# A change to a kernel

A Trainium2 kernel in raw Bass. Each change is traced through the code before it is run; then its result is given, and at the end why.

## The inputs

From the reference program:

~~~python
D_MODEL = 1024
BATCH = 1
SEQ = 512
DEPTH = 1
LRU_WIDTH = 1024
LRU_BLOCKS = 16
LRU_BLOCK_W = LRU_WIDTH // LRU_BLOCKS
CONV_WIDTH = 4
LRU_C = 8.0
HEAD_DIM = 64
N_Q_HEADS = 16
N_KV_HEADS = 4
Q_PER_KV = N_Q_HEADS // N_KV_HEADS
ATTN_WIDTH = N_Q_HEADS * HEAD_DIM
KV_WIDTH = N_KV_HEADS * HEAD_DIM
WINDOW = 128
BLOCK = 128
ROPE_THETA = 10000.0
D_FF = 2816
MACARON_SCALE = 0.5
NORM_EPS = 1e-6
MASK_VALUE = -1e30
IN_WIDTH = 2 * LRU_WIDTH + ATTN_WIDTH + 2 * KV_WIDTH + 2 * D_MODEL
IN_SPLITS = (
    LRU_WIDTH,
    2 * LRU_WIDTH,
    2 * LRU_WIDTH + ATTN_WIDTH,
    2 * LRU_WIDTH + ATTN_WIDTH + KV_WIDTH,
    2 * LRU_WIDTH + ATTN_WIDTH + 2 * KV_WIDTH,
    2 * LRU_WIDTH + ATTN_WIDTH + 2 * KV_WIDTH + D_MODEL,
)
DEPTH_2 = 2
GRID_W = 64
CTX_LEN = 256
N_EVEN = (DEPTH_2 + 1) // 2
N_ODD = DEPTH_2 // 2
EPS = 1e-6
FOURIER_GROUPS = 4
FOURIER_GROUP_DIM = 128
FOURIER_WIDTH = FOURIER_GROUPS * FOURIER_GROUP_DIM
CONV_GROUPS = 4
CONV_WIDTH_2 = 512
CONV_K = 3
def setup_inputs(seed=0):
    out = dict(first_inputs(seed))
    for name, value in second_inputs(seed + 1).items():
        if name != "x":
            out[name + "_2"] = value
    return out
def setup_inputs(seed=0):
    import zlib
    import numpy as np
    out = dict(_drawn_inputs(seed))
    spreads = {}
    factors = {'lru_b_a': 8.0,
     'lru_b_x': 8.0,
     'attn_sinks': 4.373,
     'ffn2_post_g': 2.977,
     'ctx_2': 4.66,
     'b_mod_2': 4.467,
     'norm_mix_g_2': 6.726,
     'norm_ffn_g_2': 35.295,
     'q_norm_g_2': 64.0,
     'k_norm_g_2': 64.0,
     'sink_logit_2': 8.0,
     'b_router_g_2': 64.0,
     'b_router_e_2': 64.0}
    for name, (base, spread) in spreads.items():
        noise = np.random.default_rng([zlib.crc32(name.encode()), seed]).standard_normal(out[name].shape)
        drawn = base * np.exp(spread * noise) if base else spread * noise
        out[name] = __import__('jax').numpy.asarray(drawn.astype(out[name].dtype))
    for name, factor in factors.items():
        out[name] = (out[name] * factor).astype(out[name].dtype)
    return out
~~~

## The kernel

This version passes the check below. Parts that the changes do not touch are left out, as marked.

~~~python
from contextlib import ExitStack
import numpy as np
import concourse.bass as bass
from concourse import mybir
F32 = mybir.dt.float32
F32R = mybir.dt.float32r
I32 = mybir.dt.int32
U32 = mybir.dt.uint32
ACT = mybir.ActivationFunctionType
ALU = mybir.AluOpType
AX = mybir.AxisListType
P = 128
D = 1024
KT = D // P
S = 512
C = 256
SC = S + C
# ... lines 18 to 23 left out
NE = 32
NG = 4
EF = 512
MB = 64
NBMAX = -(-2 * SC // MB) + NE
TABW = NBMAX + 1
# ... lines 30 to 37 left out
XBR, QT, KV, VT, GA, GATE, GL, PL, PA, OUT1 = 0, 8, 16, 18, 20, 28, 36, 44, 52, 60
# ... lines 39 to 61 left out
    rounds, loads, plan, at = 1, 0, {}, {"w": 0, "d": 0}
# ... lines 63 to 72 left out
CONSTS = [("ident", 128), ("ones", 128), ("swap1", 128), ("swap2", 128), ("headsum", 128), ("before", 128),
          ("mask1", 256), ("mask2", 384), ("eps", 1), ("half", 1), ("gdesc", NG), ("edesc", NE), ("head", 4 * P), ("of_head", 32), ("tri_lt", NE), ("tri_le", NE), ("count", max(TABW, MB)), ("spread", MB), ("tok", 2 * TT), ("thr", 16)]
DFT = [("cs_d", 2 * P), ("c_ctx", 2 * C), ("s_ctx", 2 * C), ("c_lat", 4 * S), ("s_lat", 4 * S)]
def offsets(fields):
    at, out = 0, {}
# ... lines 78 to 84 left out
def program(nc, d):
    ctx = ExitStack()
    with ctx:
        def sb(name, shape, dt=F32):
            return ctx.enter_context(nc.sbuf_tensor(name, shape, dt))
        def sem(name):
            return ctx.enter_context(nc.semaphore(name))
# ... lines 92 to 102 left out
        w_low = [sb(f"w_low{s}", [P, SLOT], F32R) for s in range(2)]
        u_split = sb("u_split", [P, KT * SC], F32R)
        u_high = u_split[:, 0:KT * S].rearrange("p (k t) -> p k t", k=KT)
        u_low = sb("u_low", [P, KT, S], F32R)
        w_high = sb("w_high", [P, 2, PIECE], F32R)
        act_high = sb("act_high", [P, FT, S], F32R)
        act_low = sb("act_low", [P, FT, S], F32R)
        sb("big_rest", [P, BIG - 2 * FT * S])
        tabs_split = sb("tabs_split", [P, 4, S], F32R)
        cxt = cxt_s[:, :].rearrange("p (k t) -> p k t", k=KT)
        lat = sb("lat", [P, KT, S])
        vecs = sb("vecs", [P, VEC_N])
        consts = sb("consts", [P, CONST_N])
        mod = sb("mod", [P, 2, 6, KT, 2])
        amod = sb("amod", [P, 2, 2, 2, KT])
        half_g = sb("half_g", [P, 2, KT])
        lam8 = sb("lam8", [P, 8, KT])
        small = sb("small", [P, 96])
        rs = sb("rs", [P, SC])
        tmp = sb("tmp", [P, 4, S])
# ... lines 123 to 184 left out
        ac = part(24 * SC, [TT, 2 * P])
        u2_low = u_split[:, :].rearrange("p (k t) -> p k t", k=KT)
        y_at = 16 * SC - FT * S
        y_low = flat[1][:, y_at:y_at + KT * SC].rearrange("p (k t) -> p k t", k=KT)
        u2_high = y_low
        y_high = flat[0][:, 0:KT * SC].rearrange("p (k t) -> p k t", k=KT)
        ring_at = 24 * SC - FT * S, FT * S - PIECE
        assert TT * 2 * P >= PIECE and 24 * SC + TT * 2 * P + DFT_AT["c_lat"][0] <= FT * S + ring_at[1]
        even_ring = [flat[1][:, a:a + PIECE] for a in ring_at]
        ffn_ring = [w_high[:, h, :] for h in range(2)]
        dft = part(24 * SC + TT * 2 * P, [DFT_AT["c_lat"][0]])
        csd = dft[:, 0:2 * P]
        c_ctx = dft[:, 2 * P:2 * P + 2 * C].rearrange("p (l t) -> p l t", l=2)
        s_ctx = dft[:, 2 * P + 2 * C:2 * P + 4 * C].rearrange("p (l t) -> p l t", l=2)
        c_lat = ar_f[:, 0:4 * S].rearrange("p (l t) -> p l t", l=4)
        s_lat = tmp[:, :, :]
        sq_out = part(m0_at + 2 * D, [KT, S])
        assert att2 <= FT * S and KT * SC <= ring_at[0]
        h_high, h_low = flat[1][:, 0:KT * SC].rearrange("p (k t) -> p k t", k=KT), u2_low
        wslot = [part(2048 * c, [2048]) for c in range(6)]
        wside = [v[:, 0:2048] for v in slot] + [ar_f[:, c * 2048:(c + 1) * 2048] for c in range(2)] + \
            [v[:, :, :].rearrange("p a t -> p (a t)") for v in (tabs, tmp)]
        m0 = 6 * 2048
        xg = part(m0, [D])
        xT = part(m0 + D, [KT, MB])
        hsil = part(m0 + D + EF, [EF])
        hmul = part(m0 + 2 * D, [EF])
        hT = part(m0 + 2 * D + EF, [EF // P, MB])
        ysb = part(m0 + 2 * D + EF + 256, [D])
        scal = part(m0 + 3 * D + 256 + EF, [12, TT])
        third_at = m0 + 3 * D + 256 + EF + 12 * TT
        wthird = [ar_u[:, c * 2048:(c + 1) * 2048] for c in (0, 2, 1)] + [part(third_at + c * 2048, [2048]) for c in range(3)]
        wsets = [wslot, wside, wthird]
        rotated = 10
        assert m0 == m0_at
        yrows = [[part((2 * t + x) * D, [D]) for x in range(2)] for t in range(TT)]
        row_bufs = [xg] + [part(third_at + n * D, [D]) for n in range(2)] + [part(m0 + D, [D])]
        rt = third_at + 2 * D
        lg = part(rt, [TT, ROUTE])
        lgT = part(m0 + D, [SC])
        ge = part(rt + 216, [TT, NG])
        gsel = part(rt + 240, [TT, NG])
        ecand = part(rt + 264, [TT, NE])
        elog = part(rt + 456, [TT, NE])
        oh = [part(rt + 648 + 192 * n, [TT, NE]) for n in range(2)]
        choices = part(rt + 648, [2, TT, NE])
        both = part(rt + 1032, [TT, NE])
        picked = part(rt + 1032, [2, TT, NE])
        rank = part(rt + 1224, [TT, NE])
        over = part(rt + 1416, [TT, NE])
        wr = part(rt + 1608, [KT, ROUTE])
        nbb = part(rt + 1968, [P])
        cmpb = part(rt + 2096, [TABW + 1])
        col = part(rt + 2096 + TABW + 1, [8])
        pos_f = part(rt + 2200, [2, 2, TT])
        place = part(rt + 2200 + 4 * TT, [2, TT])
        at_place = part(m0 + D, [2 * TT, P])
        in_block = part(m0 + D + 2 * TT * P, [2 * TT, TABW])
        used, tab_f = (part(rt + 2200 + 6 * TT + TABW * n, [TABW]) for n in range(2))
        tab_u = sb("tab_u", [P, TABW], U32)
        out_u = sb("out_u", [P, TABW], U32)
        idx_u = sb("idx_u", [P, 1], U32)
        put_u = sb("put_u", [P, 1], U32)
        exp_i = sb("exp_i", [1, TABW + 2], I32)
        two_banks = [ctx.enter_context(nc.psum_tensor(f"bank{2 * i}_{2 * i + 1}", [P, 1024], F32)) for i in range(2)]
        bank = [two_banks[i // 2][:, (i % 2) * 512:(i % 2 + 1) * 512] for i in range(4)]
        bank += [ctx.enter_context(nc.psum_tensor(f"bank{i}", [P, 512], F32)) for i in range(4, 8)]
        loaded, vecs_loaded, x_loaded = sem("loaded"), sem("vecs_loaded"), [sem(f"x_loaded{n}") for n in range(4)]
        small_loaded, dft_loaded = sem("small_loaded"), sem("dft_loaded")
        wload = [sem(f"wload{s}") for s in range(2)]
        full = [sem(f"full{j}") for j in range(4)]
        free = [sem(f"free{j}") for j in range(4)]
        phase_done = sem("phase_done")
        mod_load = [sem(f"mod_load{h}") for h in range(2)]
        mod_done, crow_loaded, crow_ready, tabs_loaded = (sem(n) for n in ("mod_done", "crow_loaded", "crow_ready", "tabs_loaded"))
        an_ready, lat_ready, vh_ready, v_ready = (sem(n) for n in ("an_ready", "lat_ready", "vh_ready", "v_ready"))
        sqk_ready, pair_ready, pair_summed = (sem(n) for n in ("sqk_ready", "pair_ready", "pair_summed"))
        sqd_ready, acc_ready = (sem(n) for n in ("sqd_ready", "acc_ready"))
        silu_ready, scaled_ready = sem("silu_ready"), sem("scaled_ready")
        sq_ready, ssum_ready, std_ready, u_ready = (sem(n) for n in ("sq_ready", "ssum_ready", "std_ready", "u_ready"))
        cond_ready, cxt_loaded, csq_ready = sem("cond_ready"), sem("cxt_loaded"), sem("csq_ready")
        wh_ready, wh_used, wl_ready = sem("wh_ready"), sem("wh_used"), sem("wl_ready")
        mh_ready, mu_ready, mx_ready = (sem(n) for n in ("mh_ready", "mu_ready", "mx_ready"))
        un_ready, ah_ready, act_ready = (sem(n) for n in ("un_ready", "ah_ready", "act_ready"))
        xc_ready, roped = sem("xc_ready"), sem("roped")
        lin_full, lin_free = sem("lin_full"), sem("lin_free")
        gx_ready, decay_ready, msq_ready, mult_ready = (sem(n) for n in ("gx_ready", "decay_ready", "msq_ready", "mult_ready"))
        rcol_full, rcol_ready = sem("rcol_full"), sem("rcol_ready")
        gate_ready = sem("gate_ready")
        rope_full, rope_free = sem("rope_full"), sem("rope_free")
        qsq_ready, qsum_full, qstd_ready, qn_ready = (sem(n) for n in ("qsq_ready", "qsum_full", "qstd_ready", "qn_ready"))
        qrec_ready, qspread_full = sem("qrec_ready"), sem("qspread_full")
        s_full, s_evac, max_ready = (sem(n) for n in ("s_full", "s_evac", "max_ready"))
        exp_ready, t_full, t_evac = (sem(n) for n in ("exp_ready", "t_full", "t_evac"))
        rec_ready, rec_full, rec_copied, o_full, o_evac = (sem(n) for n in ("rec_ready", "rec_full", "rec_copied", "o_full", "o_evac"))
        ac_full, ac_ready, dft_full = (sem(n) for n in ("ac_full", "ac_ready", "dft_full"))
        mrg_ready = sem("mrg_ready")
        routing = {n: sem(n) for n in ("lg_full", "lg_copied", "exps_in", "exps", "routed", "route_sums", "expert", "table",
                                       "xt_tr", "xt_cp", "xt_out", "y_last", "got0", "got1", "sum_ready", "sum_tr", "sum_read")}
        moe = [routing | {n: sem(f"{n}_{l}") for n in
                          ("gathered", "xt_full", "xt_ready", "gate_full",
                           "up_full", "sg_ready", "h_ready", "htp_full", "ht_ready", "y_ready", "y_written",
                           "w2_done")} for l in range(2)]
        mload = [[sem(f"mload{g}_{l}") for g in range(3)] for l in range(2)]
        sload = [[sem(f"sload{g}_{l}") for g in range(3)] for l in range(2)]
        tload = [sem(f"tload{g}") for g in range(3)]
        mdone = [[sem(f"mdone{c}_{l}") for c in range(2)] for l in range(2)]
        stored = sem("stored")
        block = ctx.enter_context(nc.Block())
        TILES_OF = [TT, LT]
        GROUP = (0, 1, 0, 1, 2, 2)
        def loads(l, b, g):
            if b % 3 == 0:
                return mload[l][g], 32 * (b // 3 + 2)
            if b % 3 == 1:
                return sload[l][g], 32 * (b // 3 + 2)
            return tload[g], 32 * ((rotated // 3) * l + b // 3 + 1)
        ROUTED = "onehot", "nblk", "cmp"
        ROUTE_SUMS = "logits", "counts", "ranks", "starts", "exp_row", "tab_full"
        def routed(l, step):
            return (len(ROUTED) + 2 * TT) * l + ROUTED.index(step) + 1
        def placed(l, n):
            return (len(ROUTED) + 2 * TT) * l + len(ROUTED) + n
        def route_sum(l, step):
            return len(ROUTE_SUMS) * l + ROUTE_SUMS.index(step) + 1
        EARLY_ROWS = 4
        class Phase:
            def __init__(self, eng):
                self.eng, self.n = eng, 0
            def end(self):
                self.n += 1
                self.eng.drain().then_inc(phase_done, 1)
                self.eng.wait_ge(phase_done, 4 * self.n)
        UNITS = 4 * KT
        Y_ORDER = [0, 4, 5, 1, 6, 7, 2, 3]
        R_EO, L_EO, W_EO = plan["even_out"][0], plan["even_out"][1], PIECES_BEFORE["even_out"]
        HALVES = [slice(h * PIECE, (h + 1) * PIECE) for h in range(2)]
        def in_ring(p):
            return flat[0][:, FT * S - (4 - p) * PIECE:FT * S - (3 - p) * PIECE] if p in (2, 3) else even_ring[p % 2]
        R_EI, L_EI, W_EI = plan["even_in"][0], plan["even_in"][1], PIECES_BEFORE["even_in"]
        STREAMS = (0, 0, S), (1, S, C)
        def out_ring(p):
            return hx[:, 0:PIECE] if p == 0 else even_ring[p % 2]
        def unit(second, U):
            n, kv, i = U // 8, U // 4 % 2, U % 4
            lo, hi = max(n - 1, 0), (min(n + 1, LT - 1) if second else n) + 1
            return 4 * kv + i, n, kv, lo, hi, (lo - n + 1) * P, hi - lo + (2 if second else 0)
        def turned(second, U, g=0):
            return (UNITS if second else 0) + sum(-(-2 * unit(second, u)[6] // 4) for u in range(U)) + g
        HEAD_TILES = [kt2[:, x, a:b] for x in range(2) for a, b in ((0, S), (S, SC))] + [qt2[:, x, :] for x in range(KT)]
        ROTATED = [0, 2] + list(range(4, 4 + KT))
        NORMS = f[0:8, 4:7, :]
        R_QKV, L_QKV, W_QKV = plan["qkv"][0], plan["qkv"][1], PIECES_BEFORE["qkv"]
        SQ_DONE = 2 * KT
        def width(T):
            return HEAD_TILES[T].shape[1]
        def qkv_ring(p):
            return flat[1][:, KT * SC + p % 4 * PIECE:KT * SC + (p % 4 + 1) * PIECE]
        def ffn_piece(q):
            if q < 4 * GU_ROUNDS:
                j = q % 4
                return j // 2, slice((j % 2) * PIECE, (j % 2 + 1) * PIECE), q % 4
            T, p = divmod(q - 4 * GU_ROUNDS, DOWN_PIECES)
            return T % 2, slice(p * PIECE, min((p + 1) * PIECE, SLOT)), q % 4
        def ring_of(p):
            return p if p < 4 else p % 2
        def piece_at(p):
            return p % 4 // 2, slice((p % 2) * PIECE, (p % 2 + 1) * PIECE)
        R_MIX, W_MIX = plan["mixer"][0], PIECES_BEFORE["mixer"]
        ATT_STEPS = 3 * (UNITS + 3)
# ... lines 355 to 366 left out
        def _(sp):
# ... lines 368 to 373 left out
            def stream(name, its, first=0):
                r0, l0, c0 = plan[name]
                with sp.Fori(first, its) as i:
                    for s in range(2):
                        sp.wait_ge(full[2 * s + 1], r0 + i)
                        sp.dma_start(slot[s][:, 0:CHUNK],
                                     d["w"][bass.ds(c0 + 2 * i + s, 1)].rearrange("a p n -> (a p) n")).then_inc(wload[s], 16)
            def stream_down(name):
                r0, l0, c0 = plan[name]
                with sp.Fori(0, 2) as i:
                    for t in range(4):
# ... lines 385 to 389 left out
                        sp.dma_start(slot[s][:, :],
                                     d["wd"][bass.ds(c0 + 4 * i + t, 1)].rearrange("a p n -> (a p) n")).then_inc(wload[s], 16)
            def stream_paired(name, its):
                r0, l0, c0 = plan[name]
                with sp.Fori(0, its) as i:
                    for s in range(2):
# ... lines 396 to 398 left out
                        sp.dma_start(slot[s][:, 0:CHUNK],
                                     d["w"][bass.ds(c0 + 2 * i + s, 1)].rearrange("a p n -> (a p) n")).then_inc(wload[s], 16)
            def stream_experts(l):
# ... lines 402 to 406 left out
                def load(c, e, n=0, wanted=None):
                    dst = wsets[n][c].rearrange("p (k f) -> p k f", k=4 if c < 4 else 2)
                    src = (w1, w3, w2)[c // 2][bass.ds(e + l * NE, 1), c % 2].rearrange("e p k f -> (e p) k f")
                    sp.dma_start(dst, src, cond=wanted).then_inc((mload[l], sload[l], tload)[n][GROUP[c]], 16)
                def block_of(b, done, n=0):
                    e = sp.value_load(exp_i[0:1, bass.ds(b, 1)], min_val=0, max_val=NE - 1)
# ... lines 413 to 438 left out
                last = sp.value_load(exp_i[0:1, TABW:TABW + 1], min_val=15, max_val=NBMAX - 1)
                pairs = sp.value_load(exp_i[0:1, TABW + 1:TABW + 2], min_val=2, max_val=NBMAX // 2 - rotated // 2)
# ... lines 441 to 458 left out
                for b in range(3, rotated):
                    block_of(b, b - 2, b % 3)
                block_of(rotated, rotated - 2, 1)
                block_of(rotated + 1, rotated, 0)
                with sp.Fori(1, pairs) as i:
                    block_of(2 * i + rotated, 2 * i + rotated - 1, 1)
                    block_of(2 * i + rotated + 1, 2 * i + rotated, 0)
                with sp.Fori(2 * pairs + rotated, last + 1) as b:
                    block_of(b, b, 1)
                sp.wait_ge(q["gate_full"], last + 1)
# ... lines 469 to 482 left out
            for t in range(LT):
                sp.wait_ge(moe[1]["sum_read"], TT + t + 1)
                sp.dma_start(d["out"][:, :, t * P:(t + 1) * P], lat[:, :, t * P:(t + 1) * P]).then_inc(stored, 16)
            sp.wait_ge(stored, 16 * LT)
        @block.tensor
        def _(pe):
            phase = Phase(pe)
            norms = [0]
            def split_products(out, piece, low, high, ready, first, last, free_piece=True, low_ready=None):
                n = len(high)
                for k in range(n):
                    if ready:
                        ready(k)
# ... lines 496 to 501 left out
                for k in range(n):
                    mm = nc.tensor.matmul(out, piece[1][k], high[k], start=False, stop=(last and k == n - 1))
# ... lines 504 to 512 left out
            def opening(J, r0, w0, piece):
# ... lines 514 to 518 left out
                for k in range(KT):
                    pe.wait_ge(v_ready, KT * J + k + 1)
                    last = k == KT - 1
                    for j in range(3):
# ... lines 523 to 525 left out
                        if last:
                            mm.then_inc(wh_used, 1)
                        if j < 2:
                            mm = nc.tensor.matmul(bank[j][:, :], wl[k], uh[k], start=False, stop=last)
                            if last:
# ... lines 531 to 539 left out
            def gate_up(n, J):
# ... lines 541 to 552 left out
                with pe.Fori(1, GU_ROUNDS) as i:
                    for j in range(4):
                        tile(j, w0 + j + 1 + i * 4, r0 + i)
            def split_round(name, i, w0, parts, ready, rings=ffn_ring, js=range(4)):
                r0, _, _ = plan[name]
                for j in js:
# ... lines 559 to 562 left out
                    split_products(bank[j][:, :], piece, *parts[j], ready[j], True, True).then_inc(full[j], 1)
            def split_dense(name, its, w0, parts, ready, rings=ffn_ring):
                with pe.Fori(0, its) as i:
                    split_round(name, i, w0, parts, ready, rings)
            def down(n):
                r0, _, _ = plan[f"down{n}"]
                w0 = PIECES_BEFORE[n]
                with pe.Fori(0, 2) as i:
# ... lines 571 to 589 left out
            def both_opening(w0, r0, ring, high, low0):
# ... lines 591 to 593 left out
                for k in range(KT):
                    pe.wait_ge(mu_ready, low0 + k + 1)
                    at, first, last = slice(k * P, (k + 1) * P), k == 0, k == KT - 1
                    for h in range(2):
# ... lines 598 to 600 left out
                        if last:
                            mm.then_inc(wh_used, 1)
                        for st, a, n in STREAMS:
                            mm = nc.tensor.matmul(bank[2 * h + st][:, 0:n], w_low[0][:, HALVES[h]][:, at], high[:, k, a:a + n],
                                                  start=False, stop=last)
                            if last:
# ... lines 607 to 692 left out
            def moe_layer(l):
# ... lines 694 to 705 left out
                def rows(t):
# ... lines 707 to 711 left out
                for t in range(EARLY_ROWS):
                    rows(t)
# ... lines 714 to 718 left out
                nc.tensor.matmul(bank[3][:, 0:nt * NE], const("before"), flat_both, start=True, stop=False)
# ... lines 720 to 727 left out
                for t in range(EARLY_ROWS, nt):
                    rows(t)
# ... lines 730 to 736 left out
                lo, hi = slice(0, MB), slice(MB, 2 * MB)
                def spread_x(b, part, fetched):
                    pe.wait_ge(q["gathered"], 16 * fetched)
                    nc.tensor.matmul(bank[2][:, 0:MB], xg[part, 0:D:KT], ident[part, part], start=True, stop=True)
                    for k in range(1, KT):
                        tr = nc.tensor.transpose(bank[2][:, k * MB:(k + 1) * MB], xg[part, k:D:KT], ident[part, part])
# ... lines 743 to 763 left out
                def out(b, held, first=False):
                    w, landed = held
                    pe.wait_ge(q["ht_ready"], b + 1)
                    if not first:
                        pe.wait_ge(q["y_ready"], b)
# ... lines 769 to 776 left out
                def spread_h(b):
                    pe.wait_ge(q["h_ready"], b + 1)
                    nc.tensor.matmul(bank[6][:, 0:MB], hmul[hi, 0:EF:EF // P], ident[hi, hi], start=True, stop=True)
                    for k in range(1, EF // P):
                        tr = nc.tensor.transpose(bank[6][:, k * MB:(k + 1) * MB], hmul[hi, k:EF:EF // P], ident[hi, hi])
                    tr.then_inc(q["htp_full"], 1)
                pe.wait_ge(q["expert"], l + 1)
                last = pe.value_load(exp_i[0:1, TABW:TABW + 1], min_val=15, max_val=NBMAX - 1)
                pairs = pe.value_load(exp_i[0:1, TABW + 1:TABW + 2], min_val=2, max_val=NBMAX // 2 - rotated // 2)
# ... lines 786 to 791 left out
                for b in range(rotated):
                    block(b, rotating(b), (hi, lo)[b % 2], (b + 1) // 2 + 1, b == 0)
                with pe.Fori(0, pairs) as i:
                    block(2 * i + rotated, in_side(i + 5), hi, i + rotated // 2 + 1)
                    block(2 * i + rotated + 1, in_main(i + 6), lo, i + rotated // 2 + 2)
                with pe.Fori(pairs + rotated // 2, last + 1 - pairs - rotated // 2) as n:
                    block(n + pairs + rotated // 2, in_side(n), lo, n + 2)
# ... lines 799 to 850 left out
            def mixer_tile(t, lo, hi, ready=None):
# ... lines 852 to 855 left out
                for n in range(2 * KT):
# ... lines 857 to 859 left out
                    if ready and n % 2 == 0:
                        ready(n // 2)
# ... lines 862 to 931 left out
            with pe.Fori(1, 4) as i:
# ... lines 933 to 1098 left out
        def _(act):
            phase = Phase(act)
            norms = [0]
            def squares(src, u, a=0, last=True, after=None):
                for k in range(KT):
# ... lines 1104 to 1106 left out
                    if last:
# ... lines 1108 to 1118 left out
            def junction(J, g, high_of, ready, from_x=False):
                for k in range(KT):
# ... lines 1121 to 1124 left out
                    nc.scalar.activation(high_of(k), lat[:, k, :], ACT.Copy, scale=g[:, k:k + 1]).then_inc(ready, 1)
# ... lines 1126 to 1236 left out
            def att_rows(second, G):
                N = (UNITS // 4 if second else 0) + G
                act.wait_ge(rec_full, 2 * N + 1)
                nc.scalar.activation(rec_rows, bank[7][0:8, 0:P], ACT.Copy).then_inc(rec_copied, 1)
            def att_spread(second, G):
                N = (UNITS // 4 if second else 0) + G
                act.wait_ge(rec_full, 2 * N + 2)
                if N:
                    act.wait_ge(o_evac, N)
                nc.scalar.activation((rec2 if second else rec1).rearrange("p i q -> p (i q)"), bank[7][:, :], ACT.Copy).then_inc(rec_copied, 1)
            def moe_layer(l):
                q, nt = moe[l], TILES_OF[l]
                act.dma_start(wr, d["wr"][l]).then_inc(small_loaded, 16)
                shifts(l, 1, 8 + 2 * l, nt == TT)
                act.wait_ge(q["lg_full"], l + 1)
                i = nc.scalar.activation(lgT[0:ROUTE, 0:S], bank[2][0:ROUTE, :], ACT.Copy)
                if nt == TT:
                    i = nc.scalar.activation(lgT[0:ROUTE, S:SC], bank[3][0:ROUTE, 0:C], ACT.Copy)
                i.then_inc(q["lg_copied"], 1)
                act.wait_ge(q["exps_in"], 2 * l + 1)
                nc.scalar.activation(ge[:, 0:nt, :], ge[:, 0:nt, :], ACT.Exp).then_inc(q["exps"], 1)
                def rows(t):
                    row = row_bufs[t % len(row_bufs)]
                    act.wait_ge(q["xt_tr"], TT * l + t + 1)
                    if t > 0 and t % len(row_bufs) == 0:
                        act.wait_ge(q["xt_out"], 16 * (TT * l + t))
                    nc.scalar.activation(row[:, 0:512], bank[0][:, :], ACT.Copy)
                    nc.scalar.activation(row[:, 512:D], bank[1][:, :], ACT.Copy).then_inc(q["xt_cp"], 1)
                    act.wait_ge(q["xt_cp"], TT * l + t + 1)
                    act.dma_start(d["rows"][l][t * P:(t + 1) * P, :], row).then_inc(q["xt_out"], 16)
                for t in range(EARLY_ROWS):
                    rows(t)
                act.wait_ge(q["exps_in"], 2 * l + 2)
                nc.scalar.activation(scal[:, 5, 0:nt], scal[:, 4, 0:nt], ACT.Exp).then_inc(q["exps"], 1)
                for t in range(EARLY_ROWS, nt):
                    rows(t)
                def silu(b, first=False):
                    act.wait_ge(q["gate_full"], b + 1)
                    if not first:
                        act.wait_ge(q["h_ready"], b)
                    nc.scalar.activation(hsil[MB:2 * MB, :], bank[0][0:MB, :], ACT.Silu).then_inc(q["sg_ready"], 1)
                def copy_y(b, rows, written=None):
                    act.wait_ge(q["w2_done"], b + 1)
                    if written is not None:
                        act.wait_ge(q["y_written"], 16 * written)
                    nc.scalar.activation(ysb[rows, 0:EF], bank[4][0:MB, :], ACT.Copy)
                    nc.scalar.activation(ysb[rows, EF:D], bank[4][MB:2 * MB, :], ACT.Copy).then_inc(q["y_ready"], 1)
                lo, hi = slice(0, MB), slice(MB, 2 * MB)
                act.wait_ge(q["expert"], l + 1)
                last = act.value_load(exp_i[0:1, TABW:TABW + 1], min_val=15, max_val=NBMAX - 1)
                pairs = act.value_load(exp_i[0:1, TABW + 1:TABW + 2], min_val=2, max_val=NBMAX // 2 - rotated // 2)
                for b in range(rotated):
                    silu(b, b == 0)
                    copy_y(b, (lo, hi)[b % 2], b // 2 if b > 0 and b % 2 == 0 else None)
                with act.Fori(0, pairs) as i:
                    silu(2 * i + rotated)
                    copy_y(2 * i + rotated, lo, i + rotated // 2)
                    silu(2 * i + rotated + 1)
                    copy_y(2 * i + rotated + 1, hi)
# ... lines 1296 to 1302 stand in the diff
                        act.wait_ge(q[f"got{t % 2}"], 32 * ((TT * l + t) // 2))
                    for x in range(2):
                        rows_of = d["yb"][l][x * SC + t * P:x * SC + t * P + P, :]
                        act.dma_start(yrows[t][x], rows_of).then_inc(q[f"got{t % 2}"], 16)
                if l == 0:
                    for p in range(4):
                        qkv_high(p)
                    for t in range(nt):
                        act.wait_ge(q["sum_read"], t + 1)
                        src = lat[:, :, t * P:(t + 1) * P] if t < LT else cxt[:, :, (t - LT) * P:(t - LT + 1) * P]
                        nc.scalar.activation(u2[:, :, t * P:(t + 1) * P], src, ACT.Square).then_inc(sq_ready, 1)
                phase.end()
            halves = [slice(h * PIECE, (h + 1) * PIECE) for h in range(2)]
            def mixer_high(p):
                s, at = piece_at(p)
                used = p - 3 if p < 6 else p - 1
                high(s, at, ring_of(p), 16 * (plan["mixer"][1] + p // 4 + 1), W_MIX + used, hi_ring, lows=True)
            def mixer_first():
                for p in range(2):
                    mixer_high(p)
            act.wait_ge(vecs_loaded, 16)
            ffn(1, 0, "ffn1_pre_g", 0, mixer_first)
            act.wait_ge(mod_done, len(MOD_OF[1]))
            act.dma_start(tabs[:, 0:2, :], d["rope"][:, 0:2, :]).then_inc(tabs_loaded, 16)
            for p in (2, 3):
                mixer_high(p)
            junction(1, vec("mix_pre_g"), lambda k: u_high[:, k, :], vh_ready)
            std()
            ba, bx = vec("lru_b_a"), vec("lru_b_x")
            def raw(x):
                act.wait_ge(full[x % 4], done(QT + x))
                nc.scalar.activation(qk1[:, x, :], bank[x % 4][:, :], ACT.Copy).then_inc(free[x % 4], 1)
            def values(t):
                if t == VT:
                    act.wait_ge(rcol_ready, 1)
                act.wait_ge(full[t % 4], done(t))
                for at in range(2):
                    n = 2 * (t - VT) + at
                    x = nc.scalar.activation(v1[:, n, :], bank[t % 4][:, at * C:(at + 1) * C], ACT.Copy, scale=rs_col[:, n:n + 1])
                x.then_inc(free[t % 4], 1)
            def lru_gates(t):
                act.wait_ge(lin_full, t + 1)
                if t > 3:
                    act.wait_ge(gx_ready, t - 3)
                nc.scalar.activation(gr[:, t, :], bank[4][:, :], ACT.Sigmoid, bias=ba[:, t:t + 1])
                nc.scalar.activation(gi[:, t % 4, :], bank[5][:, :], ACT.Sigmoid, bias=bx[:, t:t + 1]).then_inc(lin_free, 1)
            def decays(first, last):
                for t in range(first, last):
                    nc.scalar.activation(xbr[:, t, 0:S], gr[:, t, :], ACT.Exp, scale=lam8[:, 1, t:t + 1])
                act.drain()
                for t in range(first, last):
                    if t > 3:
                        act.wait_ge(msq_ready, t - 3)
                    nc.scalar.activation(gr[:, t, :], gr[:, t, :], ACT.Tanh, scale=lam8[:, 0, t:t + 1])
                    nc.scalar.activation(tmp[:, t % 4, :], xbr[:, t, 0:S], ACT.Square).then_inc(decay_ready, 1)
            def roots():
                for t in range(KT):
                    act.wait_ge(msq_ready, t + 1)
                    nc.scalar.activation(gr[:, t, :], gr[:, t, :], ACT.Sqrt).then_inc(mult_ready, 1)
# ... lines 1362 to 1452 left out
            squares(cxt[:, :, :], u2, S, last=False)
# ... lines 1454 to 1466 left out
            def even_chunk(c, i=0, more=True):
                s = c % 2
                for h in range(2):
# ... lines 1470 to 1472 left out
                    for st, a, n in STREAMS:
                        j = 2 * h + st
                        act.wait_ge(full[j], R_EI + 1 + c + i * 2)
                        nc.scalar.activation(pt[:, bass.ds(4 * i + 2 * c + h, 1), a:a + n].rearrange("p a t -> p (a t)"), bank[j][:, 0:n],
# ... lines 1477 to 1479 left out
            with act.Fori(1, 3) as i:
# ... lines 1481 to 1586 left out
        def _(dve):
# ... lines 1588 to 1807 left out
            def moe_layer(l):
# ... lines 1809 to 1867 left out
                nthr = -(-2 * SC // 2 // MB)
# ... lines 1869 to 1881 left out
                nc.vector.tensor_scalar(ovi, ovi, MB.bit_length() - 1, None, ALU.logical_shift_right)
# ... lines 1883 to 1891 left out
                nc.vector.scalar_tensor_tensor(elv, start, float(MB), rkv, ALU.mult, ALU.add)
# ... lines 1893 to 1901 left out
                nc.vector.scalar_tensor_tensor(place[:, :, 0:nt], blk, -float(MB), row, ALU.mult, ALU.add)
# ... lines 1903 to 1906 left out
                for t in range(nt):
                    for x in range(2):
                        nc.vector.tensor_scalar(in_block[:, 2 * t + x, :], const("count")[:, 0:TABW], pos_f[:, 1, x, t:t + 1],
                                                const("tok")[:, x * TT + t:x * TT + t + 1], ALU.is_equal, ALU.mult)
                        nc.vector.tensor_scalar(at_place[:, 2 * t + x, :].rearrange("p (n r) -> p n r", n=2),
                                                const("spread").unsqueeze(1).to_broadcast([P, 2, MB]), place[:, x, t:t + 1], None,
# ... lines 1913 to 1916 left out
                nc.vector.tensor_scalar(exp_i[0:1, TABW + 1:TABW + 2], bank[7][0:1, TABW:TABW + 1], -1.0 - rotated, None, ALU.add)
# ... lines 1918 to 1926 left out
                nc.vector.tensor_tensor(tab_u[0:MB, :], used[0:MB, :], tab_f[0:MB, :], ALU.add)
                nc.vector.tensor_tensor(tab_u[MB:P, 0:TABW - 1], used[MB:P, 1:TABW], tab_f[MB:P, 1:TABW], ALU.add)
                nc.vector.tensor_scalar(out_u[0:MB, :], used[0:MB, :], 0.0, None, ALU.add)
                nc.vector.tensor_scalar(out_u[MB:P, 0:TABW - 1], used[MB:P, 1:TABW], 0.0, None, ALU.add)
# ... lines 1931 to 1934 left out
                def mul(b, first=False):
# ... lines 1936 to 1939 left out
                    nc.vector.tensor_tensor(hmul[MB:2 * MB, :], hsil[MB:2 * MB, :], bank[0][MB:2 * MB, :], ALU.mult).then_inc(q["h_ready"], 1)
                def copy_h(b):
                    dve.wait_ge(q["htp_full"], b + 1)
                    nc.vector.tensor_copy(hT, bank[6][:, 0:EF // P * MB]).then_inc(q["ht_ready"], 1)
                dve.wait_ge(q["expert"], l + 1)
                last = dve.value_load(exp_i[0:1, TABW:TABW + 1], min_val=2, max_val=NBMAX - 1)
# ... lines 1946 to 1952 left out
                with dve.Fori(2, last + 1) as b:
# ... lines 1954 to 2216 left out
            head_normed(9)
            rope(8)
            head_normed(10)
            head_normed(11)
            rope(9)
            rope(10)
            nc.vector.tensor_scalar(minus_sinks, vec("sinks2"), -1.0, None, ALU.mult)
            dve.drain()
            for U in range(UNITS + 10):
                if U > 10 and U % 4 == 3:
                    att_outputs(True, U // 4 - 2)
                if U < UNITS:
                    att_stats(True, U)
                if U == 0:
                    rope(11)
                if UNITS <= U < UNITS + 2:
                    wo_low(2 * (U - UNITS))
                    wo_low(2 * (U - UNITS) + 1)
                if U > 0 and U % 4 == 0 and U <= UNITS:
                    att_recips(True, U // 4 - 1)
                if U > 12 and U % 4 == 1:
                    att2_split(U // 4 - 3)
            for T in range(KT):
                dve.wait_ge(full[T % 4], R_WO + T // 4 + 1)
                nc.vector.scalar_tensor_tensor(lat[:, T, :], bank[T % 4][:, :], mod[:, 1, 2, T, 0:1], lat[:, T, :], ALU.mult,
                                               ALU.add).then_inc(free[T % 4], 1)
                if T % 2 and T < 4:
                    wo_low(T + 3)
                    wo_low(T + 4)
                if 1 < T:
                    dve.wait_ge(sq_ready, SQ_DONE + TT + T)
                    if T > 2:
                        dve.drain()
                    x = nc.vector.tensor_tensor(sq_out[:, 0, :], sq_out[:, 0, :], sq_out[:, T - 1, :], ALU.add)
            x.then_inc(acc_ready, 1)
            mod_norm(1, 1, False)
            moe_layer(1)
        @block.gpsimd
        def _(pool):
            phase = Phase(pool)
            def moe_layer(l):
                q, nt = moe[l], TILES_OF[l]
                pool.wait_ge(q["table"], l + 1)
                pool.wait_ge(q["xt_out"], 16 * (TT * l + nt))
                def gather_rows(rows, places):
                    pool.indirect_dma_start(out=rows, out_offset=None, in_=d["rows"][l],
                                            in_offset=bass.IndirectOffsetOnAxis(ap=places, axis=0),
                                            bounds_check=SC - 1, oob_is_err=False).then_inc(q["gathered"], 16)
                def gather_pair(m):
                    if m > 0:
                        pool.wait_ge(q["xt_full"], 2 * m)
                    gather_rows(xg, tab_u[:, 2 * m:2 * m + 1])
                def gather_next(b):
                    pool.wait_ge(q["xt_full"], b)
                    nc.gpsimd.tensor_copy(idx_u[:, :], tab_u[:, bass.ds(b, 1)])
                    pool.drain()
                    gather_rows(xg, idx_u[:, :])
                def gather(b):
                    pool.wait_ge(q["xt_full"], b)
# ... lines 2276 to 2317 stand in the diff
                pool.wait_ge(wh_ready, count)
                nc.gpsimd.tensor_tensor(w_low[s][:, at], slot[s][:, at], rings[ring][:, 0:at.stop - at.start].bitcast(F32),
                                        ALU.subtract).then_inc(wl_ready, 1)
            def mod_loads(n):
                first = 0 if n == 1 else len(MOD_OF[1])
                for m in range(first, first + len(MOD_OF[n])):
                    if m > 1:
                        pool.wait_ge(mod_done, m - 1)
                    pool.dma_start(mslot[m % 2], d["wm"][(MOD_OF[1] + MOD_OF[2])[m] // 2]).then_inc(mod_load[m % 2], 16)
            halves = [slice(h * PIECE, (h + 1) * PIECE) for h in range(2)]
            pool.wait_ge(x_loaded[3], 16)
            mod_loads(1)
            pool.wait_ge(full[(PA - 1) % 4], done(PA - 1))
            mod_loads(2)
            for h in range(2):
                low(0, halves[h], h, W_EI + 5 + h, even_ring)
            with pool.Fori(1, 3) as i:
                for c in range(2):
                    for h in range(2):
                        low(1 - c, halves[h], h, W_EI + 2 * c + h + 3 + i * 4, even_ring)
            for h in range(2):
                low(1, halves[h], h, W_EI + 15 + h, even_ring)
            phase.end()
            for p in range(KT):
                pool.wait_ge(wh_ready, W_EO + p + 1)
                s, at = p // 2 % 2, HALVES[p % 2]
                nc.gpsimd.tensor_tensor(w_low[s][:, at], slot[s][:, at], out_ring(p).bitcast(F32), ALU.subtract).then_inc(wl_ready, 1)
            moe_layer(0)
            moe_layer(1)
def tiles(w):
    n = w.shape[1] // P
    t = w.reshape(KT, P, n, P).transpose(2, 1, 0, 3).reshape(n // 2, 2, P, KT * P)
    return t.transpose(0, 2, 1, 3).reshape(n // 2, P, CHUNK)
def moving(w):
    return w.reshape(KT, P, C).transpose(1, 0, 2).reshape(1, P, CHUNK)
def columns(v):
    return np.ascontiguousarray(v).reshape(-1, P).T
def fields(named, spec):
    return np.ascontiguousarray(np.concatenate([named[n].reshape(P, w) for n, w in spec], 1))
def rope_table(pos, freqs):
    ang = pos.astype(np.float32)[:, None] * freqs.astype(np.float32)[None, :]
    return np.cos(ang), np.sin(ang)
def constants():
    p = np.arange(P)
    out = {"ident": np.eye(P), "ones": np.ones((P, P)), "headsum": p[:, None] // HD == p[None, :] // HD,
           "swap1": p[:, None] == (p ^ (HD // 2))[None, :], "swap2": p[:, None] == (p ^ (HD // 4))[None, :],
           "before": p[:, None] < p[None, :]}
    i, s1, s2 = p[:, None], np.arange(2 * P)[None, :], np.arange(3 * P)[None, :]
    out["mask1"] = np.where((P + i - s1 >= 0) & (P + i - s1 < P), 0.0, NEG)
    out["mask2"] = np.where(np.abs(s2 - P - i) <= P, 0.0, NEG)
    out["eps"] = np.full((P, 1), EPS)
    out["half"] = p[:, None] // MB
    out["head"] = p[:, None, None] == 2 * np.arange(4)[:, None] + p // HD
    out["of_head"] = 2 * np.arange(4)[:, None] + (p // HD)[:, None, None] == np.arange(8)[None, :]
    out["gdesc"] = np.tile(np.arange(NG, 0, -1), (P, 1))
    out["edesc"] = np.tile(np.arange(NE, 0, -1), (P, 1))
    e = np.arange(NE)
    out["tri_lt"], out["tri_le"] = np.tile(e[:, None] < e, (P // NE, 1)), np.tile(e[:, None] <= e, (P // NE, 1))
    at = np.arange(MB)
    out["spread"] = np.tile(at // 4 + 16 * (at % 4), (P, 1))
    out["count"] = np.tile(np.arange(max(TABW, MB)), (P, 1))
    place = np.arange(2)[:, None] * SC + P * np.arange(TT)
    out["tok"] = 1 + p[:, None] + place.reshape(1, -1)
    out["thr"] = np.tile(MB * np.arange(16), (P, 1))
# ... lines 2382 to 2392 left out
def fourier():
# ... lines 2394 to 2396 left out
    def rows(m):
        return m.reshape(-1, P, m.shape[1]).transpose(1, 0, 2).reshape(P, -1)
    (cd, sd), (cc, sc), (cl, sl) = pair(P), pair(C), pair(S)
    out = {"cs_d": np.concatenate([cd, sd], 1), "c_ctx": rows(cc), "s_ctx": rows(-sc), "c_lat": rows(cl), "s_lat": rows(-sl)}
    return fields({k: v.astype(np.float32) for k, v in out.items()}, DFT)
def kernel(**inputs):
# ... lines 2403 to 2444 left out
    d["rows"] = [nc.dram_tensor(f"rows{l}", (t, D), F32, kind="Internal").ap() for l, t in enumerate((SC, S))]
# ... lines 2446 to 2450 left out
~~~

## The check

Each version is built for the chip and then run in the instruction-level simulator with its race detector on. The run must end, and the outputs must be finite and agree with the reference within bounds. A version can fail by a data race, a semaphore race, a deadlock, NaN or inf, wrong values, a read of memory that it has not written, or a refusal by the build. The simulator fills memory that was never written with NaN and refuses most reads of bytes that still belong to an earlier tile. The race detector takes semaphore waits and drains, with what follows from them, as order. Queue order serves between TensorE's matmuls and transposes, except in the row-tile case below; on another engine it does not order a compute instruction's write after an earlier compute instruction's read, whatever the distance. It also counts as data races, when nothing orders them, two engines on one PSUM bank and 32-partition quadrant, reads included; two matmuls from different row tiles of one tiling mode into one bank and quadrant; and two Pool instructions in which different Q7 cores both read or both write the same 16 partitions, the cores being counted from each operand's start partition. A wait on an engine's compute instruction covers its earlier compute instructions. Most reads of SBUF or PSUM bytes last written under another tensor's name are refused, padding included.

## Change 1, to the kernel above

~~~diff
--- before.py
+++ after.py
@@ -1296,7 +1296,7 @@
                 with act.Fori(pairs + rotated // 2, last + 1 - pairs - rotated // 2) as n:
                     silu(n + pairs + rotated // 2)
                     copy_y(n + pairs + rotated // 2, lo, n)
-                act.wait_ge(q["y_last"], l + 1)
+                act.wait_ge(q["y_last"], 16 * (l + 1))
                 phase.end()
                 for t in range(nt):
                     if t > 1:
@@ -2276,42 +2276,38 @@
                     nc.gpsimd.tensor_copy(idx_u[0:MB, :], tab_u[0:MB, bass.ds(b, 1)])
                     pool.drain()
                     gather_rows(xg[0:MB, :], idx_u[0:MB, :])
-                def scatter_rows(rows, places):
+                def scatter_rows(rows, places, written="y_written"):
                     pool.indirect_dma_start(out=d["yb"][l], out_offset=bass.IndirectOffsetOnAxis(ap=places, axis=0), in_=rows,
-                                            in_offset=None, bounds_check=2 * SC - 1, oob_is_err=False).then_inc(q["y_written"], 16)
+                                            in_offset=None, bounds_check=2 * SC - 1, oob_is_err=False).then_inc(q[written], 16)
                 def scatter_pair(m):
                     if m > 0:
                         pool.wait_ge(q["y_written"], 16 * m)
                     pool.wait_ge(q["y_ready"], 2 * m + 2)
                     scatter_rows(ysb, out_u[:, 2 * m:2 * m + 1])
-                def scatter_next(b, m):
+                def scatter_next(at, ready, m):
                     pool.wait_ge(q["y_written"], 16 * m)
-                    pool.wait_ge(q["y_ready"], b + 2)
-                    nc.gpsimd.tensor_copy(put_u[:, :], out_u[:, bass.ds(b, 1)])
+                    nc.gpsimd.tensor_copy(put_u[:, :], out_u[:, bass.ds(at, 1)])
                     pool.drain()
+                    pool.wait_ge(q["y_ready"], ready)
                     scatter_rows(ysb, put_u[:, :])
-                def scatter(b, at, m):
-                    pool.wait_ge(q["y_written"], 16 * m)
-                    pool.wait_ge(q["y_ready"], b + 1)
-                    nc.gpsimd.tensor_copy(put_u[0:MB, :], out_u[0:MB, bass.ds(at, 1)])
-                    pool.drain()
-                    scatter_rows(ysb[0:MB, :], put_u[0:MB, :])
                 gather_pair(0)
                 pool.wait_ge(q["expert"], l + 1)
                 last = pool.value_load(exp_i[0:1, TABW:TABW + 1], min_val=15, max_val=NBMAX - 1)
                 pairs = pool.value_load(exp_i[0:1, TABW + 1:TABW + 2], min_val=2, max_val=NBMAX // 2 - rotated // 2)
                 for m in range(1, rotated // 2 + 1):
                     gather_pair(m)
-                    scatter_pair(m - 1)
-                with pool.Fori(0, pairs) as i:
-                    gather_next(2 * i + rotated + 2)
-                    scatter_next(2 * i + rotated, i + rotated // 2)
-                with pool.Fori(pairs + rotated // 2, last + 1 - pairs - rotated // 2) as n:
-                    at = nc.s_assert_within(n + pairs + rotated // 2, 14, NBMAX - 1)
-                    gather(at + 1)
-                    scatter(n + pairs + rotated // 2, at, n)
-                    pool.wait_ge(q["y_written"], 16 * n + 16)
-                pool.drain().then_inc(q["y_last"], 1)
+                    if m < rotated // 2:
+                        scatter_pair(m - 1)
+                with pool.Fori(rotated // 2 - 1, pairs + rotated // 2 - 1) as m:
+                    scatter_next(2 * m, 2 * m + 2, m)
+                    gather_next(2 * m + 4)
+                with pool.Fori(pairs + rotated // 2 - 1, last + 1 - pairs - rotated // 2 - 1) as m:
+                    b = m + pairs + rotated // 2 + 1
+                    gather(nc.s_assert_within(b + 1, 15, NBMAX))
+                    scatter_next(nc.s_assert_within(2 * m, 12, NBMAX - 2), b, m)
+                nc.gpsimd.tensor_copy(put_u[0:MB, :], out_u[0:MB, bass.ds(last, 1)])
+                pool.wait_ge(q["y_ready"], last + 1)
+                scatter_rows(ysb[0:MB, :], put_u[0:MB, :], "y_last")
                 phase.end()
                 phase.end()
             def low(s, at, ring, count, rings=ffn_ring):
~~~

### Trace

1. Hunks in order.
   - ACT `moe_layer`: the wait on `y_last` goes from `l + 1` to `16 * (l + 1)`.
   - Pool `scatter_rows`: gains `written`, which selects the semaphore (`y_written` or `y_last`).
   - `scatter_next(at, ready, m)`: the `y_ready` wait moves after the copy into `put_u` and its drain. The half-tile `scatter` is removed.
   - Rotated loop: the fifth `scatter_pair` is dropped.
   - First Fori: scatters pair m, then gathers column 2m+4.
   - Second Fori: gathers b+1, then scatters column 2m over 128 rows.
   - New tail: a copy into `put_u[0:MB]`, a `y_ready` wait, and a 64-row scatter on `y_last`. The drain that incremented `y_last` and the per-trip `y_written` wait are gone.

2. Constants. SC = 768 and MB = 64, so NBMAX = 24 + 32 = 56 and TABW = 57. rotated = 10 and rotated // 2 = 5. `pairs` has min 2 and `last` min 15. The DVE line adds `-1.0 - rotated` to the block count, so it starts from last − 10; the lines that finish it are left out. The bounds fit a halving: last = 15 gives 5 // 2 = 2. The tail then has T = last − 2·pairs − 9 trips, which is 1 or 2. If T could exceed 2, column 2m would outrun block b; the printed minima (15 and 2, giving T = 2) agree with T ≤ 2.

3. Is any pair skipped or doubled in the scatters? The rotated loop runs m = 1..5, with `scatter_pair(m - 1)` for m < 5, so pairs 0..3 go out. The first Fori starts at m = 4: `scatter_next(8, 10, 4)` waits `y_written` ≥ 64 (four scatters), copies `out_u[:, 8]`, waits `y_ready` ≥ 10 (blocks 0..9) and scatters blocks 8 and 9. Then `gather_next(12)`. The next trip is m = 5: column 10, ready 12, `y_written` 80, then gather 14. The last trip is m = pairs+3: column 2·pairs+6, gather 2·pairs+10. The old gathers ran 12..2·pairs+10, the same set. Pairs 0..pairs+3 are out at exit.

4. Second Fori, m from pairs+4 to last − pairs − 5 exclusive, T trips. Take pairs = 2, last = 15, T = 2.
   - m = 6: b = 14, `gather(15)`, `scatter_next(12, 14, 6)`: blocks 12 and 13, correct.
   - m = 7: b = 15, `gather(16)`, `scatter_next(14, 15, 7)`: column 14 with 128 rows after `y_ready` ≥ 15.
   With last = 14 + 2 = 16, pairs = 3: T = 1, only m = 7, column 14, ready 16, blocks 14 and 15; the tail then does block 16. The asserts hold: 2m is at least 12 and at most 54, and b+1 lies in 15..56.

5. The m = 7 scatter in the T = 2 case sends the upper half too. `out_u[MB:P, 14]` is `used[MB:P, 15]`, the destinations of block 15, while `ysb[hi]` still holds block 13. Does that leave wrong rows in `yb`? The tail rewrites the rows of block 15 from `ysb[lo]`. Order between the two DMAs: ACT's `copy_y(n + pairs + rotated // 2, lo, n)` for block 15 has n = 8 and waits `y_written` ≥ 128, which is scatters m = 0..7. The tail scatter waits `y_ready` ≥ 16, which follows that copy. So the stale write lands first and the right one last. The values survive.

6. Does reordering a gather ahead of the scatter deadlock? At m = 6, `gather(15)` waits `xt_full` ≥ 15, so block 14's input must be spread by PE. The body of PE's `block` is left out; its arguments suggest the next block's spread happens inside the current block, here block 13. The `ysb` chain up to there needs `copy_y(12, lo, 6)`, which needs six scatters (0..5, already issued), and `copy_y(13, hi)` has no written wait. At m = 7, `gather(16)` waits `xt_full` ≥ 16; block 14's copy needs n = 7, and scatters 0..6 are issued. No cycle appears in what is printed.

7. The `y_last` count. The DMA adds 16 per layer, and the semaphore is shared by both layers through `routing`, so 16 after layer 0 and 32 after layer 1. ACT waits 16·(l+1). The earlier scatters were awaited by ACT itself through `y_written` before the last `copy_y`, so the later reads of `yb` are covered. Other waiters on `y_last`, if any, lie in lines left out.

8. Now `put_u`. In `scatter_next` the order is: wait `y_written` ≥ 16·m (every earlier scatter has finished reading `put_u`), copy, drain, wait, scatter. Both hazards there are closed: the wait closes the write after the earlier DMA's read, the drain closes the DMA's read after the copy.

9. The tail, same questions:
   `nc.gpsimd.tensor_copy(put_u[0:MB, :], out_u[0:MB, bass.ds(last, 1)])`
   `pool.wait_ge(q["y_ready"], last + 1)`
   `scatter_rows(ysb[0:MB, :], put_u[0:MB, :], "y_last")`
   For last = 15 the preceding instruction that touches `put_u` is the m = 7 scatter, an indirect DMA taking its offsets from `put_u[:, 0:1]`. Nothing between that scatter and the copy waits for its completion (`y_written` ≥ 128). The old trip ended in `pool.wait_ge(q["y_written"], 16 * n + 16)`, which is removed. So `put_u[0:MB]` is rewritten while the DMA may still be reading it as offsets. The `y_ready` wait does imply `y_written` 128 through ACT, but it stands after the copy and cannot hold it.

10. Second hazard at the same place: is the new `put_u` read ordered after the copy? Between them stands only a wait on ACT's `y_ready`. ACT's chain to that value runs through scatter 7, issued before the copy, so it says nothing about the copy's completion. There is no `pool.drain()`, unlike in `scatter_next` and `gather`. The Trainium skill's GPSIMD page warns that consecutive Pool instructions are not a barrier between the Q7 cores, so a Pool instruction reading partitions another core wrote can see stale bytes. The descriptor generation on two cores reads 64 partitions of offsets that four cores wrote. The read after write on `put_u` is unordered.

11. Could the loop exit order it? Fori bounds come from registers of the Pool engine alone; no printed line puts a drain at the exit. The `phase.end()` drain comes after the tail scatter, too late.

12. Remaining places. `idx_u` in the second Fori: `gather(b)` waits `xt_full` first, which follows the previous gather's landing. `ysb` under the tail scatter: rows lo, written by block last and ordered by `y_ready`. Operands: `put_u` is U32 SBUF, as before; the copy of a dynamic column is the same form as earlier ones.

13. Weighing. Column arithmetic, semaphore counts and the stale upper half close. The tail copy into `put_u` has two open edges on every schedule: a write after the scatter DMA's offset read with its wait removed, and a scatter reading it with no drain after the copy. A race detector that takes only waits and drains as order is expected to report `put_u` in layer 0's tail, before any value comparison. Forecast: a data race.

Verdict before the run: it fails with a data race (chance of passing: 8 in 100).

### Result

The version failed with a data race.

~~~text
RaceCondition: Single-core race (core 0)
WRITE(put_u) without proper synchronization with prior op READ(put_u) that updates y_written_0 to 256, but this WRITE only waited on y_written_0 >= 240.
Prior Instruction I-15845 :  PL DMACopy out=[dt.float32@yb0_set:[[1024, 1536], [1, 1024]]] in=[dt.float32@big_set+15104:[[22560, 128], [1, 1024]], dt.uint32@put_u_set:[[1, 128], [1, 1]], R[Pool_val_1535_15843]] queue=qPoolDynamic mode=Copy oob_is_err=False cce_op=AluOpType.bypass single_packet=False ant_dge_precooked=False  update:S[y_written_0]+=16
Current Instruction I-15854 :  PL TensorCopy out=[dt.uint32@put_u_set:[[1, 64], [1, 1]]] in=[dt.uint32@out_u_set:R[Pool_tmp_15857][[57, 64], [1, 1]]] 
~~~

## Trying a fix

Step 9 found this: the count 256 is scatter m = 15 reading `put_u`; 240 is its own `scatter_next` wait, all that the tail copy inherits. Waiting on `y_ready` first brings in ACT's `y_written` wait; a drain closes step 10's edge.

~~~diff
--- before.py
+++ after.py
@@ -2306,6 +2306,7 @@
                     gather(nc.s_assert_within(b + 1, 15, NBMAX))
                     scatter_next(nc.s_assert_within(2 * m, 12, NBMAX - 2), b, m)
+                pool.wait_ge(q["y_ready"], last + 1)
                 nc.gpsimd.tensor_copy(put_u[0:MB, :], out_u[0:MB, bass.ds(last, 1)])
-                pool.wait_ge(q["y_ready"], last + 1)
+                pool.drain()
                 scatter_rows(ysb[0:MB, :], put_u[0:MB, :], "y_last")
                 phase.end()
~~~

ACT's copy for block `last` waits for 16 * (last - pairs - 5), exactly the pair scatters issued, so `y_ready` at `last + 1` orders the copy after the last offset read. The drain orders the new read. No count changes, and every awaited scatter is already issued, so no deadlock appears. The remaining risk is a waiter on `y_last` in left-out lines, or a second fault in layer 1 that the first one hid. Chance of passing: 86 in 100.

The patched version passed the check.

The run confirms that the moved wait and the new drain together pass the check, both layers included; the patched version was not run on a chip. It does not show whether the check needed the drain, since no message reported the edge that the drain closes. The patch cures the fault. It gives up the tail copy's overlap with the wait for `y_ready`; the change otherwise stands. The forecast's caution about other waiters on `y_last` concerned left-out lines.

## Why change 1 failed

The deciding rule comes from the check: on Pool, queue order does not order a compute instruction's write after an earlier DMA's read, so a scatter's read of its offsets ends, for the detector, only at a wait on its completion, at an explicit drain of Pool, or at something that follows from one.

Before the change, `scatter` waited `pool.wait_ge(q["y_written"], 16 * m)` before its copy, the loop waited for `16 * n + 16` after each scatter, and a drain stood between the copy and the DMA.

Whether a chip would be harmed by the reported pair is unclear, since the printed code does not show when the DMA reads its offsets. For the undrained copy, the Trainium skill's GPSIMD page reports as measured on trn2 that a Pool instruction can read stale bytes which another core wrote in the preceding Pool instruction; no run here shows that this scatter met it.

The trace in hindsight. The forecast of a data race was right, and step 9 decided it: it named the tail copy, the pending scatter and the removed wait, with 128 for its own example of `last` = 15. Step 9 also saw that `y_ready` implies that count through ACT, which is what the patched version uses.

Step 10's second fault, no drain between the tail copy and the scatter, was not reported by the message; the patched version closes it with `pool.drain()`. Step 2 rested on left-out lines for the value of `pairs`, and step 6 on a guess about PE's `block`. The message settles step 11's doubt: the loop exit supplied no order that the checker accepts. The failing run settled nothing about the values in step 5; the patched version's pass shows that the outputs agree with the reference for the inputs run.

To carry over. When a per-trip completion wait is dropped on Pool and a tail after the loop reuses the offset buffer, check that a wait on the last DMA's own count, one that follows from it, or an explicit drain stands before the tail's overwrite, and a drain, or a wait that covers the overwrite's completion, between that overwrite and the DMA reading it.
